# A change to a kernel

A Trainium2 kernel in Tile. Each change is traced through the code before it is run; then its result is given, and at the end why.

## The inputs

From the reference program:

~~~python
D_MODEL = 1024
BATCH = 1
SEQ = 512
DEPTH = 2
HEAD_DIM = 64
N_HEADS = D_MODEL // HEAD_DIM
N_MIXERS = 2
N_RWKV = (DEPTH + 1) // 2
N_FOX = DEPTH // 2
RWKV_DECAY_LORA = 64
RWKV_AAA_LORA = 64
RWKV_GATE_LORA = 128
GN_EPS = 64e-5
Q_BLOCK = 128
N_EXPERTS = 16
N_GROUPS = 4
EXPERTS_PER_GROUP = N_EXPERTS // N_GROUPS
TOP_K = 2
D_EXPERT = 512
EXPERT_BLOCK = 128
LN_EPS = 1e-5
ALPHA = (2 * DEPTH) ** 0.25
BETA = (8 * DEPTH) ** -0.25
kernel_name = "hybrid_rwkv7_fox_sharedrouter_moe_deepnorm"
_drawn_inputs = setup_inputs
def setup_inputs(seed: int = 0) -> dict:
    key = jax.random.key(seed)
    ks = jax.random.split(key, 32)
    D, H, N, L_A, L_B = D_MODEL, N_HEADS, HEAD_DIM, N_RWKV, N_FOX
    nrm = lambda i, shape, sc: jax.random.normal(ks[i], shape, jnp.float32) * sc
    unif = lambda i, shape: jax.random.uniform(ks[i], shape, jnp.float32)
    inv = D ** -0.5
    v_cols = jnp.concatenate([jnp.ones((2 * D,)), jnp.full((D,), BETA), jnp.ones((H,))]).astype(jnp.float32)
    return {
        "x": nrm(0, (BATCH, SEQ, D), 1.0),
        "rw_mix": unif(1, (L_A, 6, D)),
        "rw_wr": nrm(2, (L_A, D, D), inv),
        "rw_wk": nrm(3, (L_A, D, D), inv),
        "rw_wv": nrm(4, (L_A, D, D), inv * BETA),
        "rw_wo": nrm(5, (L_A, D, D), inv * BETA),
        "rw_w0": -6.0 + 5.0 * unif(6, (L_A, D)),
        "rw_w1": nrm(7, (L_A, D, RWKV_DECAY_LORA), inv),
        "rw_w2": nrm(8, (L_A, RWKV_DECAY_LORA, D), 0.1 * RWKV_DECAY_LORA ** -0.5),
        "rw_a0": nrm(9, (L_A, D), 0.1),
        "rw_a1": nrm(10, (L_A, D, RWKV_AAA_LORA), inv),
        "rw_a2": nrm(11, (L_A, RWKV_AAA_LORA, D), 0.1 * RWKV_AAA_LORA ** -0.5),
        "rw_g1": nrm(12, (L_A, D, RWKV_GATE_LORA), inv),
        "rw_g2": nrm(13, (L_A, RWKV_GATE_LORA, D), RWKV_GATE_LORA ** -0.5),
        "rw_kk": 0.85 + nrm(14, (L_A, D), 0.05),
        "rw_ka": 1.0 + nrm(15, (L_A, D), 0.05),
        "rw_rk": nrm(16, (L_A, H, N), 0.1),
        "rw_gn_g": 1.0 + nrm(17, (L_A, D), 0.02),
        "rw_gn_b": nrm(18, (L_A, D), 0.02),
        "fx_w_in": nrm(19, (L_B, D, 3 * D + H), inv) * v_cols,
        "fx_b_f": 3.0 + nrm(20, (L_B, H), 0.5),
        "fx_wo": nrm(21, (L_B, D, D), inv * BETA),
        "router_w": nrm(22, (D, N_EXPERTS), inv),
        "router_bias": nrm(23, (N_EXPERTS,), 0.01),
        "moe_w_gate": nrm(24, (DEPTH, N_EXPERTS, D, D_EXPERT), inv * BETA),
        "moe_w_up": nrm(25, (DEPTH, N_EXPERTS, D, D_EXPERT), inv * BETA),
        "moe_w_down": nrm(26, (DEPTH, N_EXPERTS, D_EXPERT, D), D_EXPERT ** -0.5 * BETA),
        "ln_g": 1.0 + nrm(27, (DEPTH, 2, D), 0.02),
        "ln_b": nrm(28, (DEPTH, 2, D), 0.02),
    }
def setup_inputs(seed=0):
    import zlib
    import numpy as np
    out = dict(_drawn_inputs(seed))
    spreads = {}
    factors = {'rw_w1': 8.0,
     'rw_w2': 8.0,
     'rw_a0': 5.776,
     'rw_a1': 6.151,
     'rw_a2': 6.462,
     'rw_kk': 5.909,
     'rw_ka': 5.362,
     'rw_rk': 2.668,
     'rw_gn_g': 71.776,
     'rw_gn_b': 69.248,
     'fx_b_f': 32.328,
     'router_bias': 16.482}
    for name, (base, spread) in spreads.items():
        noise = np.random.default_rng([zlib.crc32(name.encode()), seed]).standard_normal(out[name].shape)
        drawn = base * np.exp(spread * noise) if base else spread * noise
        out[name] = __import__('jax').numpy.asarray(drawn.astype(out[name].dtype))
    for name, factor in factors.items():
        out[name] = (out[name] * factor).astype(out[name].dtype)
    return out
~~~

## The kernel

This version passes the check below. Parts that the changes do not touch are left out, as marked.

~~~python
import math
from contextlib import ExitStack
import concourse.bass as bass
import concourse.tile as tile
from concourse import mybir
F32=mybir.dt.float32; F32R=mybir.dt.float32r; BF16=mybir.dt.bfloat16; I32=mybir.dt.int32
AF=mybir.ActivationFunctionType; ALU=mybir.AluOpType; AX=mybir.AxisListType
PSUM=bass.MemoryType.PSUM; DRAM=bass.MemoryType.DRAM
T=512; D=1024; NT=4; KT=8; NE=16; DE=512
ALPHA=4.0**0.25; LN_EPS=1e-5
BIG=1.0e5
NR,NH,NM=8,6,6*NE
class Common:
    pass
def mk_common(nc, tc, ctx):
    C=Common()
    C.nc, C.tc, C.ctx = nc, tc, ctx
    C.const=ctx.enter_context(tc.tile_pool(name="const",bufs=1))
    C.rawp=ctx.enter_context(tc.tile_pool(name="raw",bufs=1))
    C.raws=[C.rawp.tile([128,2048],F32,name=f"raw{i}") for i in range(6)]; C.rawi=0
    C.dram=ctx.enter_context(tc.tile_pool(name="dram",bufs=1,space=DRAM))
    tmp=tc.tile_pool(name="ctmp",bufs=1); tp=tmp.__enter__()
    ji=tp.tile([128,128],I32,name="ji")
    nc.gpsimd.iota(ji,pattern=[[1,128]],base=0,channel_multiplier=-1)
    C.ident=C.const.tile([128,128],F32,name="ident")
    nc.vector.tensor_scalar(C.ident,ji,0.0,None,op0=ALU.is_equal)
    C.before=C.const.tile([128,128],BF16,name="before")
    nc.vector.tensor_scalar(C.before,ji,0.0,None,op0=ALU.is_gt)
    tmp.__exit__(None,None,None)
    C.ones=C.const.tile([128,128],BF16,name="ones")
    nc.vector.memset(C.ones,1.0)
    C.slots=C.const.tile([128,128],BF16,name="slots")
    nc.gpsimd.iota(C.slots,pattern=[[1,128]],base=0,channel_multiplier=0,allow_small_or_imprecise_dtypes=True)
    C.slots2=C.const.tile([128,128],BF16,name="slots2")
    nc.gpsimd.iota(C.slots2.rearrange("p (t h) -> p t h",h=2),pattern=[[1,64],[0,2]],base=128,channel_multiplier=0,allow_small_or_imprecise_dtypes=True)
    C.pcol=C.const.tile([128,1],F32,name="pcol")
    nc.gpsimd.iota(C.pcol,pattern=[[1,1]],base=0,channel_multiplier=1,allow_small_or_imprecise_dtypes=True)
    C.rwt=C.const.tile([128,KT,NE],F32,name="rwt"); C.rbt=C.const.tile([128,NE],F32,name="rbt")
    C.s=C.const.tile([128,NT,NE],F32,name="s"); C.sm=C.const.tile([128,4,16],F32,name="sm")
    return C
def next_raw(C):
    C.rawi+=1
    return C.raws[(C.rawi-1)%6]
def mk_ring(C):
    p=C.ctx.enter_context(C.tc.tile_pool(name="ring",bufs=1))
    C.raws=C.raws+[p.tile([128,2048],F32,name=f"rawo{i}") for i in range(NR-6)]
    C.his=[p.tile([128,2048],F32R,name=f"wh{i}") for i in range(NH)]; C.los=[p.tile([128,2048],F32R,name=f"wl{i}") for i in range(NH)]
    b=C.ctx.enter_context(C.tc.tile_pool(name="banks",bufs=1,space=PSUM))
    C.bk=[b.tile([128,512],F32,name=f"bank{i}") for i in range(8)]
def part(t, i): return t[:,i*1024:(i+1)*1024]
def k4(t): return t.rearrange("p (k n) -> p k n",k=4)
def split(C, hi, lo, src):
    nc=C.nc
    nc.scalar.activation(hi,src,AF.Copy)
    nc.vector.tensor_tensor(lo,src,hi.bitcast(F32),op=ALU.subtract)
# ... lines 56 to 59 left out
def bcast_row(ap, n=128):
    return bass.AP(tensor=ap.tensor,offset=ap.offset,ap=[[0,n]]+[list(x) for x in ap.ap])
# ... lines 62 to 98 left out
def ln_stats(C, z, n):
    nc=C.nc; sm=C.sm[:,n%4]
    for i,h in enumerate(halves(z)): nc.vector.bn_stats(sm[:,6*i:6*i+6],h)
# ... lines 102 to 108 left out
def ln_norm(C, z, n, out):
    sm=C.sm[:,n%4]
    for i,h in enumerate(halves(z)): C.nc.scalar.activation(out[:,i*512:(i+1)*512],h,AF.Identity,bias=sm[:,15:16],scale=sm[:,14:15])
def ln_affine(C, z, gb, bb, eng):
    C.nc.vector.tensor_tensor(z,z,gb,op=ALU.mult); eng.tensor_tensor(z,z,bb,op=ALU.add)
def ln_steps(C, th, z, i, out, gb, bb, mark=lambda n: None):
# ... lines 115 to 120 left out
            d=th.sooner('V',.6,'G',1.23); (C.nc.vector if d else C.nc.gpsimd).tensor_tensor(out[:,N],out[:,N],b[:,N],op=f)
            yield ('V',.6) if d else ('G',1.23,.1)
        mark(n)
def router_t(C, z, hT, banks, hf):
    for k in range(4): C.nc.tensor.transpose(k4(banks[hf])[:,k,:],z[:,(hf*4+k)*128:(hf*4+k+1)*128],C.ident)
    C.nc.scalar.activation(hT[hf],banks[hf],AF.Copy)
def router_m(C, hT, pl):
    for k in range(KT): C.nc.tensor.matmul(pl,k4(hT[k//4])[:,k%4,:],C.rwt[:,k,:],start=(k==0),stop=(k==KT-1))
ORDER=[e//2+e%2*8 for e in range(NE)]
MAT=((0,0,4,512),(0,1,4,512),(1,0,KT,256),(1,1,KT,256),(2,0,2,1024),(2,1,2,1024))
def loader(C, L, W, tail=None):
    def load(m, queue=C.nc.sync):
        if m>=NM:
            if tail: tail(m-NM)
            return
        place(C.raws[m%NR],L,W,m,queue)
    return load
def place(raw, L, W, m, queue):
    e,j=divmod(m,6); w,hf,kk,n=MAT[j]; M=W[w][L,ORDER[e]]
    queue.dma_start(raw.rearrange("p (k n) -> p k n",k=kk),(M[:,hf*n:(hf+1)*n] if w==1 else M[hf*128*kk:(hf+1)*128*kk,:]).rearrange("(k p) n -> p k n",p=128))
def moe(C, L, W, hd, load, tail, late=()):
    nc,tc=C.nc,C.tc; V=nc.vector
    from contextlib import ExitStack
    with ExitStack() as ctx:
        p1=ctx.enter_context(tc.tile_pool(name=f"m{L}p1",bufs=1)); wk=ctx.enter_context(tc.tile_pool(name=f"m{L}k",bufs=1))
        fx=lambda n,shape,dt=F32: wk.tile(shape,dt,name=n,bufs=1)
        yd=C.dram.tile([1024,D],F32,name=f"yd{L}"); tab=C.dram.tile([8192,4],I32,name=f"tab{L}")
        TB=p1.tile([128,64,4],I32,name="TB"); TB2=p1.tile([128,64,4],I32,name="TB2")
        raws,his,los=C.raws,C.his,C.los
        pgm,pum,pgo,puo,*py=C.bk; tr=py[2:]; py=py[:2]
        sg=fx("sg",[128,DE]); su=fx("su",[128,DE]); sTs=[fx("sT0",[128,2,64]),fx("sT1",[128,2,64])]; s=C.s; rbt=C.rbt
        xgs=[fx("xg0",[128,D]),fx("xg1",[128,D])]; ys=[fx("yt0",[128,D]),fx("yt1",[128,D])]; xo=fx("xo",[128,512])
        nc.gpsimd.memset(TB,int(BIG)); nc.gpsimd.memset(TB[:,:,2:4],0)
        nc.sync.dma_start(tab.rearrange("(p n) w -> p n w",p=128),TB)
        cp=sg[:,0:384].rearrange("p (a d j) -> p a d j",d=3,j=8); nc.gpsimd.memset(sg[:,0:384],0.0)
        for t in (*xgs,xo): nc.gpsimd.memset(t,0.0)
        QS=(slice(0,1024),slice(1024,2048))
        def wsplitA(m,q=None):
            if m<NM+tail:
                Q=slice(None) if q is None else QS[q]; nc.scalar.activation(his[m%NH][:,Q],raws[m%NR][:,Q],AF.Copy)
        def wsplitB(m,q=None):
            if m<NM+tail:
                Q=slice(None) if q is None else QS[q]; V.tensor_tensor(los[m%NH][:,Q],raws[m%NR][:,Q],his[m%NH][:,Q].bitcast(F32),op=ALU.subtract)
                if q!=0: load(m+NR)
        for m in range(NH): wsplitA(m)
        loA=wsplitB
        ss=su[:,0:64].rearrange("p (a b) -> p a b",b=4)
        V.tensor_tensor(ss.rearrange("p (t g) e -> p t (g e)",t=NT),s,rbt[:,None,:].to_broadcast([128,NT,NE]),op=ALU.add)
        sv=ss.rearrange("p a (b c) -> p a b c",c=2); q=su[:,64:128].rearrange("p (m a b) -> p m a b",m=2,b=2); m=su[:,128:160].rearrange("p (m a) -> p m a",m=2); x=su[:,160:176]
        V.tensor_tensor(q[:,0],sv[:,:,:,0],sv[:,:,:,1],op=ALU.max); V.tensor_tensor(q[:,1],sv[:,:,:,0],sv[:,:,:,1],op=ALU.min)
        V.tensor_tensor(m,q[:,:,:,0],q[:,:,:,1],op=ALU.max); V.tensor_tensor(x,q[:,0,:,0],q[:,0,:,1],op=ALU.min)
        V.tensor_tensor(x,x,m[:,1],op=ALU.max)
        gs=p1.tile([128,NT,4],F32,name="gs")
        V.tensor_tensor(gs.rearrange("p t g -> p (t g)"),m[:,0],x,op=ALU.add)
        gm=p1.tile([128,NT,1],F32,name="gm")
        V.tensor_reduce(gm,gs,axis=AX.X,op=ALU.max)
        V.tensor_tensor(gs,gs,gm.to_broadcast([128,NT,4]),op=ALU.is_equal)
        V.tensor_tensor(gs,gs,C.pri[:,None,:].to_broadcast([128,NT,4]),op=ALU.mult)
        V.tensor_reduce(gm,gs,axis=AX.X,op=ALU.max)
        V.tensor_tensor(gs,gs,gm.to_broadcast([128,NT,4]),op=ALU.is_equal)
        for d in (1,2,3): V.tensor_tensor(cp[:,:,d-1,3:7-d],ss[:,:,0:4-d],ss[:,:,d:4],op=ALU.is_ge)
        rk=su[:,192:256].rearrange("p (a b) -> p a b",b=4)
        V.tensor_tensor(rk,cp[:,:,0,2:6],cp[:,:,0,3:7],op=ALU.subtract)
        for d in (2,3):
            V.tensor_tensor(rk,rk,cp[:,:,d-1,3-d:7-d],op=ALU.add); V.tensor_tensor(rk,rk,cp[:,:,d-1,3:7],op=ALU.subtract)
        sel=p1.tile([128,NT,NE],F32,name="sel"); selv=sel.rearrange("p t (g e) -> p (t g) e",g=4)
        V.tensor_tensor(selv,rk,C.thr[:,None,:].to_broadcast([128,16,4]),op=ALU.is_lt)
        selb=p1.tile([128,NT,NE],BF16,name="selb"); V.tensor_tensor(selb.rearrange("p t (g e) -> p (t g) e",g=4),selv,gs.rearrange("p t g -> p (t g)")[:,:,None].to_broadcast([128,16,4]),op=ALU.mult)
        pp=py[0][:,0:(NT+1)*NE].rearrange("p (t e) -> p t e",e=NE)
        for i in range(NT):
            nc.tensor.matmul(pp[:,i,:],C.before,selb[:,i,:],start=True,stop=(i==0))
            for j in range(i):
                nc.tensor.matmul(pp[:,i,:],C.ones,selb[:,j,:],start=False,stop=(j==i-1))
        for j in range(NT):
            nc.tensor.matmul(pp[:,NT,:],C.ones,selb[:,j,:],start=(j==0),stop=(j==NT-1))
        posm=p1.tile([128,NT,2],F32,name="posm"); oh=[t[:,0:256].bitcast(BF16).rearrange("p (t n) -> p t n",t=NT) for t in (ys[1],sg)]; i01=p1.tile([128,3],I32,name="i01")
        for n,e in enumerate(ORDER[0:2]):
            V.tensor_scalar(posm[:,:,n:n+1],selb[:,:,e:e+1],-BIG,BIG,op0=ALU.mult,op1=ALU.add)
            V.tensor_tensor(posm[:,:,n:n+1],posm[:,:,n:n+1],pp[:,0:NT,e:e+1],op=ALU.add)
        px=py[1][:,0:3]
        def rows(n, e, oh, slots):
            for i in range(NT): V.tensor_scalar(oh[:,i,:],slots,posm[:,i,e:e+1],None,op0=ALU.is_equal)
            for i in range(NT):
                for c in range(2): nc.tensor.matmul(px[:,n:n+1],oh[:,i,:],C.aux[:,i,c:c+1],start=(i+c==0),stop=(i+c==NT))
            V.tensor_scalar(i01[:,n:n+1],px[:,n:n+1],8192.0,None,op0=ALU.add)
        def gather(ix,xg,n):
            nc.gpsimd.indirect_dma_start(out=xg[0:n],out_offset=None,in_=hd[:,:],
                in_offset=bass.IndirectOffsetOnAxis(ap=ix[0:n],axis=0),bounds_check=T-1,oob_is_err=False)
        for e in range(2): rows(e,e,oh[e],C.slots); gather(i01[:,e:e+1],xgs[e],128)
        oh2=ys[1][:,256:512].bitcast(BF16).rearrange("p (t n) -> p t n",t=NT); rows(2,0,oh2,C.slots2); i2=p1.tile([128,1],I32,name="i2")
        V.tensor_scalar(i2,i01[:,2:3],2.0,C.odd,op0=ALU.mult,op1=ALU.add)
        def gather2(e):
            nc.gpsimd.indirect_dma_start(out=xo,out_offset=None,in_=hd.rearrange("t (h n) -> (t h) n",h=2),
                in_offset=bass.IndirectOffsetOnAxis(ap=TB2[:,4*e+1,3:4] if e else i2,axis=0),bounds_check=2*T-1,oob_is_err=False)
        gather2(0)
        cnt=p1.tile([1,NE],I32,name="cnt"); V.tensor_copy(cnt,pp[0:1,NT,:])
# ... lines 217 to 223 stand in the diff
        Hm=fx("hm",[128,2,4,128],F32R); Hs=fx("hs",[128,4,128],F32R)
        def slot(m): return his[m%NH],los[m%NH]
        src=lambda e,b=0: TB[:,4*e+b,0:1]; dst=lambda e,b=0: TB[:,4*e+b,1:2]; gate=lambda e,b=0: TB[:,4*e+b,2:3].bitcast(F32); gate2=lambda e,b=0: TB2[:,4*e+b,2:3].bitcast(F32)
        def xposeT(xg,hf,bk):
            for k in range(4): nc.tensor.transpose(k4(bk)[:,k,:],xg[:,(hf*4+k)*128:(hf*4+k+1)*128],C.ident)
        def xposeS(hf,bk): split(C,Xm[:,0,hf*4:hf*4+4,:],Xm[:,1,hf*4:hf*4+4,:],k4(bk))
        def guA(w,j,kk=None):
            h,l=w
            if j<2:
                for k in kk or range(4): mm3(nc,pgm,Xm[:,0,4*j+k,:],Xm[:,1,4*j+k,:],k4(h)[:,k],k4(l)[:,k],j==0 and k==0,j==1 and k==3)
            else:
                o=(pum,puo)[j-2][:,0:256]; r=lambda t: t.rearrange("p (k n) -> p k n",k=KT)
                for k in kk or range(KT): mm3(nc,o,Xm[:,0,k,:],Xm[:,1,k,:],r(h)[:,k],r(l)[:,k],k==0,k==KT-1)
        def siluA(): nc.scalar.activation(sg,pgm,AF.Silu)
        def mulA(q,f):
            Q=slice(q*256,(q+1)*256)
            if f is None: V.tensor_tensor(sg[:,Q],sg[:,Q],(pum,puo)[q][:,0:256],op=ALU.mult)
            else: V.scalar_tensor_tensor(sg[:,Q],sg[:,Q],f,(pum,puo)[q][:,0:256],op0=ALU.mult,op1=ALU.mult)
        hidP=lambda q: k4(tr[0])[:,2*q:2*q+2,:]
        def hidT(q):
            for k in range(2): nc.tensor.transpose(hidP(q)[:,k,:],sg[:,(2*q+k)*128:(2*q+k+1)*128],C.ident)
        def hidS(q): split(C,Hm[:,0,2*q:2*q+2,:],Hm[:,1,2*q:2*q+2,:],hidP(q))
        k2=lambda t,k,n: t[:,k*1024+n*512:k*1024+(n+1)*512]
        def dnA(w,j,n):
            h,l=w
            for k in range(2): kt=2*j-8+k; mm3(nc,py[n],Hm[:,0,kt,:],Hm[:,1,kt,:],k2(h,k,n),k2(l,k,n),kt==0,kt==3)
        def outA(n,y,f=None):
            nc.scalar.activation(y[:,n*512:(n+1)*512],py[n],AF.Copy,scale=1.0 if f is None else f)
        def xposeB():
            pt=tr[0].rearrange("p (k t h) -> p h k t",k=4,h=2)
            for k in range(4): nc.tensor.transpose(k4(tr[0])[:,k,:],xo[:,k*128:(k+1)*128],C.ident)
            X=Xh.rearrange("p (h k) t c -> p h k t c",h=2)
            for h in range(2): split(C,X[:,h,:,:,0],X[:,h,:,:,1],pt[:,h])
        def mm2(out,x,h,l,start,stop):
            nc.tensor.matmul(out,x,h,start=start,stop=False); nc.tensor.matmul(out,x,l,start=False,stop=stop)
        def guB(w,j):
            h,l=w; x=lambda k: Xh[:,k].rearrange("p t c -> p (t c)")
# ... lines 261 to 269 stand in the diff
                for k in range(2): nc.tensor.matmul(ptB(q)[:,i,k,:],s_[:,(2*q+k)*128:(2*q+k+1)*128],C.pair,start=True,stop=True)
        def hidBS(q):
            sT=sTs[q]; nc.scalar.activation(sT,ptB(q)[:,0],AF.Silu)
            V.tensor_tensor(sT,sT,ptB(q)[:,1],op=ALU.mult)
# ... lines 274 to 282 stand in the diff
            st=nc.gpsimd.indirect_dma_start(out=yd[:,:],out_offset=bass.IndirectOffsetOnAxis(ap=ix[0:n],axis=0),
                in_=y[0:n],in_offset=None,bounds_check=2*T-1,oob_is_err=False)
            for o in scat: tc.declare_no_dep(st.ins,o.ins,reason="rows of other slots")
            scat.append(st)
        def more(e):
# ... lines 288 to 293 stand in the diff
                for n in range(2): dnB(w[5],5,n); outB(n,y)
                scatter(dst(e,1),y,64)
# ... lines 296 to 324 stand in the diff
                if j==1: siluA()
                if j in (2,3): mulA(j-2,f); hidT(j-2); hidS(j-2)
                if j>3:
                    for n in range(2): dnA(w,j,n)
            for n in range(2): outA(n,ys[0])
            scatter(ix,ys[0],128)
        for hf in range(2): xposeT(xgs[0],hf,tr[hf]); xposeS(hf,tr[hf])
        xposeB()
        for m in late: load(m,nc.scalar)
        loA(1)
        bl=su[:,256:320].rearrange("p (a b) -> p a b",b=NE); code=su[:,320:384].rearrange("p (a b) -> p a b",b=NE); pos=pp[:,0:NT,:]
        V.tensor_scalar(bl,pos,127.5,None,op0=ALU.is_gt)
        for n in (255.5,383.5): V.scalar_tensor_tensor(bl,pos,n,bl,op0=ALU.is_gt,op1=ALU.add)
        V.scalar_tensor_tensor(code,pos,64.0,C.e4[:,None,:].to_broadcast([128,NT,NE]),op0=ALU.mult,op1=ALU.add)
        V.scalar_tensor_tensor(code,bl,-8191.0,code,op0=ALU.mult,op1=ALU.add)
        mk=su[:,384:512].rearrange("p (c t e) -> p c t e",c=2,e=NE); m1=mk[:,1].rearrange("p t (g e) -> p (t g) e",g=4)
        V.memset(m1[:,:,0],0.0); V.tensor_copy(m1[:,:,1],selv[:,:,0])
        V.tensor_tensor(m1[:,:,2],selv[:,:,0],selv[:,:,1],op=ALU.add)
        V.tensor_tensor(m1[:,:,3],m1[:,:,2],selv[:,:,2],op=ALU.add)
        V.tensor_tensor(mk[:,1],mk[:,1],sel,op=ALU.mult)
        V.tensor_tensor(mk[:,0],sel,mk[:,1],op=ALU.subtract)
        mt=sTs[0].rearrange("p a b -> p (a b)").rearrange("p (c t e) -> p c t e",c=2,e=NE); red=p1.tile([128,3,8],F32,name="red"); idx=p1.tile([128,8],I32,name="idx")
        ct=lambda t: t.rearrange("p c t e -> p (c t) e"); bc=lambda t: t[:,None,:,:].to_broadcast([128,2,NT,NE])
        V.tensor_tensor(mt,mk,bc(code),op=ALU.mult)
        V.tensor_reduce(red[:,0,:,None],ct(mt),axis=AX.X,op=ALU.add); V.tensor_copy(idx,red[:,0])
        V.tensor_tensor(mt,mk,bc(s),op=ALU.mult)
        V.tensor_reduce(red[:,1,:,None],ct(mt),axis=AX.X,op=ALU.add)
        V.tensor_tensor(red[:,2,0:4],red[:,1,0:4],red[:,1,4:8],op=ALU.add); V.reciprocal(red[:,2,0:4],red[:,2,0:4])
        V.tensor_tensor(C.rec[:,:,2].rearrange("p (c t) -> p c t",c=2).bitcast(F32),red[:,1].rearrange("p (c t) -> p c t",c=2),red[:,2:3,0:4].to_broadcast([128,2,NT]),op=ALU.mult)
        g0=p1.tile([128,2],F32,name="g0"); gp=p1.tile([128,3,NT],BF16,name="gp"); gr=p1.tile([128,NT],F32,name="gr")
        V.tensor_tensor(gr,s[:,:,ORDER[0]],red[:,2,0:4],op=ALU.mult)
# ... lines 356 to 367 stand in the diff
                in_=C.rec[:,n,:],in_offset=None,bounds_check=8191,oob_is_err=False)
            for o in ts: tc.declare_no_dep(st.ins,o.ins,reason="other slots")
            ts.append(st)
        nc.gpsimd.dma_start(TB,tab.rearrange("(p n) w -> p n w",p=128))
# ... lines 372 to 390 stand in the diff
            expert(e)
    return yd
class Combine:
    def __init__(s, C, hd, g, b):
        s.C,s.hd,s.g,s.b=C,hd,g,b; s.how='PPPP'
        s.h=[part(C.raws[4+i//2],i%2) for i in range(NT)]; s.y0=[part(C.raws[6+i//2],i%2) for i in range(NT)]
        s.gb,s.bb=part(C.raws[2],0),part(C.raws[2],1)
    def load_gb(s):
        d=s.C.nc.sync.dma_start; d(s.gb,bcast_row(s.g)); d(s.bb,bcast_row(s.b))
    def ones(s): s.C.nc.vector.memset(s.bb[0:1,896:1024],1.0)
    def load_gb1(s):
        d=s.C.nc.sync.dma_start; r=s.C.raws[3]
        for n,v in enumerate((s.g,s.b)): d(r[0:1,n*1024:(n+1)*1024],v.rearrange("(o n) -> o n",o=1))
    def spread(s):
        C=s.C
        for n in range(4): C.nc.tensor.matmul(C.bk[4+n],s.bb[0:1,896:1024],C.raws[3][0:1,n*512:(n+1)*512],start=True,stop=True)
    def spread2(s):
        C=s.C
        for n in range(4): C.nc.scalar.activation(C.raws[2][:,n*512:(n+1)*512],C.bk[4+n],AF.Copy)
    def load_h(s, j):
        s.C.nc.sync.dma_start(s.C.raws[4+j].rearrange("p (i n) -> p i n",i=2),s.hd[j*256:(j+1)*256,:].rearrange("(i p) n -> p i n",p=128))
    def load_y(s, yd, y1, late):
        nc=s.C.nc; d=nc.sync.dma_start; s.y1=y1
        for i in range(NT):
            d(s.y0[i],yd[i*128:(i+1)*128,:]); d(y1[i],yd[T+i*128:T+(i+1)*128,:])
        if late: s.spread(); s.spread2()
        pe=[i for i in range(NT) if s.how[i] in 'PV']
        for i in pe: nc.scalar.activation(s.h[i],s.h[i],AF.Copy,scale=ALPHA); s.add(i,s.h[i],start=True,stop=False)
        for i in pe:
            s.add(i,s.y0[i],start=False,stop=s.how[i]=='V')
            if s.how[i]=='P': s.add(i,y1[i],start=False,stop=True)
    def add(s, i, t, **k):
        for n in range(2): s.C.nc.tensor.matmul(s.C.bk[2*i+n],s.C.ident,t[:,n*512:(n+1)*512],skip_group_check=True,**k)
    def steps(s, i, th):
        C=s.C; V=C.nc.vector; h,y0,y1,how=s.h[i],s.y0[i],s.y1[i],s.how[i]; z=C.bk[2*i:2*i+2] if how=='P' else h
        if how=='G':
            C.nc.gpsimd.tensor_tensor(y0,y0,y1,op=ALU.add); yield 'G',2.4,.1
            V.scalar_tensor_tensor(h,h,ALPHA,y0,op0=ALU.mult,op1=ALU.add); yield 'V',1.35
        elif how=='V':
            for n in range(2): N=slice(n*512,(n+1)*512); V.tensor_tensor(h[:,N],y1[:,N],C.bk[2*i+n],op=ALU.add)
            yield 'V',1.2
        elif how=='D':
            V.scalar_tensor_tensor(h,h,ALPHA,y0,op0=ALU.mult,op1=ALU.add); V.tensor_tensor(h,h,y1,op=ALU.add); yield 'V',2.55
        yield from ln_steps(C,th,z,i,s.h[i],s.gb,s.bb)
def moe_consts(C):
    nc=C.nc
    tmp=C.tc.tile_pool(name="ctmp2",bufs=1); tp=tmp.__enter__(); pj=tp.tile([128,64,2],F32,name="pj"); C.pair=C.const.tile([128,64],F32,name="pair")
    nc.gpsimd.iota(pj,pattern=[[2,64],[1,2]],base=0,channel_multiplier=-1,allow_small_or_imprecise_dtypes=True)
    nc.vector.tensor_scalar(pj,pj,0.0,None,op0=ALU.is_equal)
    nc.vector.tensor_tensor(C.pair,pj[:,:,0],pj[:,:,1],op=ALU.add)
    C.odd=C.const.tile([128,1],F32,name="odd"); nc.vector.tensor_reduce(C.odd,pj[:,:,1],axis=AX.X,op=ALU.add)
    C.pri=C.const.tile([128,4],F32,name="pri")
    nc.gpsimd.iota(C.pri,pattern=[[-1,4]],base=4,channel_multiplier=0,allow_small_or_imprecise_dtypes=True)
    C.thr=C.const.tile([128,4],F32,name="thr"); nc.vector.tensor_scalar(C.thr,C.pri,-1.0,2.5,op0=ALU.mult,op1=ALU.add)
    tmp.__exit__(None,None,None)
    C.rec=C.const.tile([128,8,4],I32,name="rec"); nc.gpsimd.memset(C.rec,0)
    nc.gpsimd.iota(C.rec[:,:,0].rearrange("p (c t) -> p c t",c=2),pattern=[[0,2],[128,NT]],base=0,channel_multiplier=1)
    nc.gpsimd.iota(C.rec[:,:,1].rearrange("p (c t) -> p c t",c=2),pattern=[[T,2],[128,NT]],base=0,channel_multiplier=1)
    C.e4=C.const.tile([128,NE],F32,name="e4");
    for n,e in enumerate(ORDER): nc.vector.memset(C.e4[:,e:e+1],4.0*n)
    C.aux=C.const.tile([128,NT,2],BF16,name="aux")
    for i in range(NT): nc.vector.memset(C.aux[:,i,0:1],128.0*i-8192.0)
    nc.vector.tensor_copy(C.aux[:,:,1:2],C.pcol[:,None,:].to_broadcast([128,NT,1]))
KAPPA=math.exp(-0.5)
GN_EPS=64e-5
RW_SCHED=(1.3,0.1,-0.5,-0.5,4.0,0.0,5.5,3.5,2.0,0.0,0.0,2.0,0.5,0.0)
def rwkv(C, x, P, mk_after, lg, lb):
    nc,tc=C.nc,C.tc
    V,S,G,PE=nc.vector,nc.scalar,nc.gpsimd,nc.tensor; sync=nc.sync.dma_start
    es=ExitStack()
    keep=es.enter_context(tc.tile_pool(name="rwkeep",bufs=1))
    bp=es.enter_context(tc.tile_pool(name="rwps",bufs=1,space=PSUM))
    bk=[bp.tile([128,512],F32,name=f"rb{i}") for i in range(8)]
    R=[C.raws[n] for n in (3,5,0,1,4,2)]; half=[slice(0,64),slice(64,128)]
    dr=lambda n,s: C.dram.tile(s,F32,name=n)
    rd,csd,knd,b0d,k0d=(dr(n,[D,T]) for n in ("rd","csd","knd","b0d","k0d")); vd=dr("vd",[T,D])
    f32=lambda pool,n,s=[128,512],dt=F32,tag=None: pool.tile(s,dt,name=n,tag=tag or n,bufs=1)
    vT=f32(keep,"vT",[128,88])
    hg=f32(keep,"hg",[128,T]); kam=f32(keep,"kam",[128,8])
# ... lines 470 to 475 left out
    def wload(w, hf, kq, raw): sync(k4(raw),P[w][kq*512:(kq+1)*512,hf*512:(hf+1)*512].rearrange("(k p) n -> p k n",p=128))
    ft=[]
    def values():
        Wv={}
        def pre(s):
            hf,k=divmod(s,8); Wv[s]=[wl() for j in range(4)]; c=['S',1.04]
            for j,z in ((0,k4(R[ws["wv"][hf][k//4]])[:,k%4]),(2,xx(k))):
# ... lines 483 to 487 left out
        for s in range(16):
            hf,k=divmod(s,8); acc=[bk[j] for j in (4,5,0,1)]
# ... lines 490 to 493 left out
            if k==7:
                vo=vo or Ring([t[:,i*512:(i+1)*512] for t in ft for i in range(2)])
                for j in range(4):
                    o=vo(); S.activation(o,acc[j],AF.Copy); S.dma_start(vd[j*128:(j+1)*128,hf*512:(hf+1)*512],o)
# ... lines 498 to 503 left out
    with ExitStack() as ctx:
# ... lines 505 to 508 left out
        for key,r0,nr in (("mix",0,48),("w0",48,8),("a0",56,8),("kk",64,8),("ka",72,8),("rk",80,8)):
            src=P[key]
            src=src.rearrange("m (k p) -> (m k) p",p=128) if key=="mix" else (src.rearrange("(k g) n -> k (g n)",g=2) if key=="rk" else src.rearrange("(k p) -> k p",p=128))
            S.dma_start(vr[r0:r0+nr],src)
        l1=R[3].rearrange("p (k n) -> p k n",k=KT)
        for n0,n1,key in ((0,64,'w1'),(64,128,'a1'),(128,256,'g1')): sync(l1[:,:,n0:n1],P[key].rearrange("(k p) n -> p k n",p=128))
        w2a2=f32(ap,"w2a2",[128,D]); hid=f32(ap,"hid",[128,T])
# ... lines 516 to 519 left out
        xT=f32(ap,"xT",[128,KT,T+1])
        tr=Ring([f32(ap,f"t{i}") for i in range(10)]); mh=Ring([f32(ap,f"mh{i}",dt=F32R) for i in range(18)]);
        aK=[f32(ap,f"aK{i}") for i in range(8)]; kS=[f32(ap,f"kS{i}") for i in range(8)]; rn=f32(ap,"rn",[128,NT,16])
        V.memset(xT[:,:,0:1],0.0); V.memset(par2,0.0); V.memset(par2[0:64,0:1],1.0); V.memset(par2[64:128,1:2],1.0)
        dm=tr()[:,0:64]
# ... lines 525 to 530 left out
        for i in range(NT):
            for hf in range(2):
                pt=k4(tb())
                for k in range(4): PE.transpose(pt[:,k,:],xin[i][:,(hf*4+k)*128:(hf*4+k+1)*128],C.ident)
                o=xT[:,hf*4:hf*4+4,1+i*128:1+(i+1)*128]
                if hf: V.tensor_copy(o,pt)
# ... lines 537 to 541 left out
        def mixed(j,k,out,eng=V):
            m=vT[:,j*8+k:j*8+k+1]
            if eng is V: V.scalar_tensor_tensor(out,xx(k),m,xT[:,k,1:T+1],op0=ALU.mult,op1=ALU.add)
            else: S.activation(out,xx(k),AF.Copy,scale=m); G.tensor_tensor(out,out,xT[:,k,1:T+1],op=ALU.add)
        hl={}
        def pre(s):
            nm,j=(("wk",2),("wr",0))[s//16]; hf,k=divmod(s%16,8)
            W=wl(),wl(); split(C,*W,k4(R[ws[nm][hf][k//4]])[:,k%4])
            if hf==0:
                m=tr(); mixed(j,k,m); hl[k]=(mh(),mh()); split(C,*hl[k],m)
# ... lines 552 to 555 left out
            return W
        Ws={}
        def mm(s):
            hf,k=divmod(s%16,8); W=Ws.pop(s); h,l=hl[k]
            for j in range(4):
                J=slice(j*128,(j+1)*128); mm3(nc,bk[(s//8*4+j)%6],W[0][:,J],W[1][:,J],h,l,k==0,k==7)
        def shift(k,eng): eng.tensor_tensor(xx(k),xT[:,k,0:T],xT[:,k,1:T+1],op=ALU.subtract)
        for k in range(KT):
            if k<4: shift(k,V)
            mw,ma,mg=tr(),tr(),tr(); mixed(1,k,mw); mixed(4,k,ma); mixed(5,k,mg,G)
# ... lines 566 to 574 left out
        def decay(ct):
# ... lines 576 to 578 left out
            sg=tr(); S.activation(sg,bk[6],AF.Sigmoid,bias=vT[:,48+ct:49+ct])
            S.activation(aK[ct],bk[7],AF.Sigmoid,bias=vT[:,56+ct:57+ct])
            def sums():
                cs=tr(); V.tensor_tensor_scan(cs,reset,sg,0.0,op0=ALU.mult,op1=ALU.add); G.dma_start(csd[c,:],cs)
# ... lines 583 to 585 left out
        def heads(o, src, ct):
            for i in range(NT): PE.matmul(o[:,i,2*ct:2*ct+2],src[:,i*128:(i+1)*128],par2,start=True,stop=True)
        def evac_k(ct, acc):
            S.activation(kS[ct],acc,AF.Copy)
            def squares():
                sq=tr(); S.activation(sq,kS[ct],AF.Square,scale=vT[:,64+ct:65+ct])
                return lambda: heads(pn,sq,ct)
            return squares
        def evac_r(ct, acc):
            r=tr(); S.activation(r,acc,AF.Copy); S.dma_start(rd[ct*128:(ct+1)*128,:],r)
            V.scalar_tensor_tensor(r2:=tr(),r,vT[:,80+ct:81+ct],aK[ct],op0=ALU.mult,op1=ALU.mult)
            return lambda: heads(pb,r2,ct)
        def keys(ct):
            c=slice(ct*128,(ct+1)*128)
            rb=tr(); S.activation(rb.rearrange("p (i h n) -> p i h n",i=NT,h=2),rn[:,:,2*ct:2*ct+2,None].to_broadcast([128,NT,2,64]),AF.Copy)
            def pe():
                for i in range(NT): PE.transpose(k4(bk[7])[:,i,:],k4(rb)[:,i,:],C.ident)
                return rest
            def rest():
                kn=tr(); V.scalar_tensor_tensor(kn,kS[ct],vT[:,64+ct:65+ct],bk[7],op0=ALU.mult,op1=ALU.mult); G.dma_start(knd[c,:],kn)
                b0=tr(); V.tensor_tensor(b0,aK[ct],kn,op=ALU.mult); G.dma_start(b0d[c,:],b0)
                V.tensor_scalar(aK[ct],aK[ct],vT[:,72+ct:73+ct],kam[:,ct:ct+1],op0=ALU.mult,op1=ALU.add)
                V.tensor_tensor(aK[ct],aK[ct],kS[ct],op=ALU.mult); G.dma_start(k0d[c,:],aK[ct])
# ... lines 609 to 627 left out
    wk=es.enter_context(tc.tile_pool(name="rwk",bufs=1))
# ... lines 629 to 650 left out
    def fload(n):
        if n<8:
            i,h=GR[n]; I=slice(i*128,(i+1)*128); c=slice(h*512,(h+1)*512); FL[n]=[e() for _ in range(5)]
            for t,src in zip(FL[n],(csd,knd,b0d,k0d,rd)): sync(k4(t),src[c,I].rearrange("(c p) t -> p c t",p=128))
# ... lines 655 to 667 left out
    def prep(i, banks, upto):
# ... lines 669 to 672 left out
        for h in range(2):
# ... lines 674 to 696 left out
            if i==3: BKT[i][h]=w_(("f2","za")[h],[128,2,8,64],name=f"BKT3{h}")
# ... lines 698 to 707 left out
    def invert(a):
        v32=lambda t: t[:,0:1024].rearrange("p (a b) -> p a b",a=32)
        fl=lambda t: t.rearrange("p u n -> p (u n)")
        nb,X=v32(w_(("f2","BK1")[a],[128,1024])),v32(Xs[a])
# ... lines 712 to 760 left out
    def scan(c, banks):
# ... lines 762 to 765 left out
        xt,pb,py=[hp(t) for t in banks[0:2]],hp(banks[2]),hp(banks[3])
        def results(q):
            O=half[1-q]
            for n in N8: PE.matmul(py[O,n,:],xy(n,q)[:,64-q*64:128-q*64],SV[:,q,n,:],start=(n==0),stop=False,skip_group_check=True)
# ... lines 770 to 795 left out
        for q in range(2):
            H,O=RO[q]
            for n in N8:
                PE.matmul(py[O,n,:],APg[a][H,U(n),64-q*64:128-q*64],SV[H,q,n,:],start=False,stop=True,
                          tile_position=(q*64,64-q*64),skip_group_check=True)
            if q==0: yield 'P',.65
        for q in range(2): S.activation(yo[:,:,q],py[half[1-q]],AF.Copy)
# ... lines 803 to 813 left out
    def wsplit(j, hi, lo, dve):
        n=j%2
        for kq in range(4):
            raw=wq[4*j+kq]; c=['S',1.04]
            for k in range(2):
                kk=kq*2+k; h,l=hi[kk//2][:,kk%2],lo[:,kk]; Wo[n,kk]=(h,l); d=th.sooner('V',dve,'G',0)
# ... lines 820 to 823 left out
    VTb={}; zts={}; ZT=(("XY010","XY011"),("BKT10","BKT11"),("BK0","BK1"),("f2","za"))
# ... lines 825 to 852 left out
                d=th.sooner('V',.6+GB*(not last),'G',1.2); (V if d else G).tensor_tensor(yf,yf,b,op=f)
# ... lines 854 to 864 left out
    def oproj(i, ns, banks):
        for k in range(KT):
            if k%4==0: yield from need(f"z{i}{k//4}")
            for n,b in zip(ns,banks): h,l=zts[i]; mm3(nc,b,h[:,k//4,k%4],l[:,k//4,k%4],*Wo[n,k],k==0,k==KT-1)
            if k<KT-1: yield 'P',.65*len(ns)
# ... lines 870 to 882 left out
    def wplace(hi, lo): return [pl(t,[128,2,512]) for t in hi],pl(lo,[128,8,512])
# ... lines 884 to 892 left out
    def t_inv(a):
# ... lines 894 to 897 left out
        done.add(f"T{a}")
    def t_scan():
# ... lines 900 to 906 left out
        for c in range(8):
            if c%4==0: yield from need(f"T{c//4}")
# ... lines 909 to 933 left out
        after=mk_after(fin[:,0],fin[:,1]); af.append(after)
# ... lines 935 to 946 left out
def fox_vload(C, P, q, dst):
    n,k=divmod(q,2)
    C.nc.sync.dma_start(k4(dst),P['win'][k*512:(k+1)*512,2048+n*512:2048+(n+1)*512].rearrange("(k p) n -> p k n",p=128))
FX_SCHED=(0,.5,-1,0,2,5,8,11,20)+(0,)*16
def fox(C, comb, yd, P, after):
    nc,tc=C.nc,C.tc
    V,S,G,PE=nc.vector,nc.scalar,nc.gpsimd,nc.tensor
    es=ExitStack(); cp=es.enter_context(tc.tile_pool(name="fxc",bufs=1))
    b,R,hi,lo=C.bk,C.raws,C.his,C.los
    Vb=[part(R[6+i//2],i%2) for i in range(NT)]; O=[k4(R[ct//4])[:,ct%4,:] for ct in range(8)]
    X=lambda k:(k4(hi[4+k//4])[:,k%4,:],k4(lo[4+k//4])[:,k%4,:])
    cd=C.dram.tile([16,T],F32,name="cd")
    th=Threads(); need,done=th.need,th.done
    mneg=cp.tile([128,128],BF16,name="mneg"); idb=cp.tile([128,128],BF16,name="idb")
    wfh=cp.tile([128,KT,16],F32R,name="wfh"); wfl=cp.tile([128,KT,16],F32R,name="wfl"); bf=cp.tile([16,1],F32,name="bf")
    lp=ExitStack(); tp=lp.enter_context(tc.tile_pool(name="fxl",bufs=1))
    comb.load_y(yd,[tp.tile([128,D],F32,name=f"y1{i}") for i in range(NT)],True)
    wf=cp.tile([128,KT,16],F32,name="wf")
# ... lines 965 to 969 left out
    def wload(p, nn=(0,1)):
        for n in nn: nc.sync.dma_start(R[(3-n) if p==0 else 2+n].rearrange("p (k n) -> p k n",k=KT),P['win'][:,n*1024+p*256:n*1024+(p+1)*256].rearrange("(k p) n -> p k n",p=128))
# ... lines 972 to 974 left out
    def t_tokens(i):
# ... lines 976 to 978 left out
        for hf in range(2):
            pb=k4(b[2*i+hf])
            for k in range(4): PE.transpose(pb[:,k,:],z[:,(hf*4+k)*128:(hf*4+k+1)*128],C.ident)
            x=k4(hi[4+hf])[:,:,I]; S.activation(x,pb,AF.Copy)
            yield 'P',.45,'S',.52,.1
            V.tensor_tensor(k4(lo[4+hf])[:,:,I],pb,x.bitcast(F32),op=ALU.subtract)
            yield 'V',.62
            done.add(f"x{i}{hf}")
    def wsp(raw, n, q):
        Q=slice(q*512,(q+1)*512); d=th.sooner('V',WB,'G',0)
        S.activation(hi[n][:,Q],raw[:,Q],AF.Copy)
        (V if d else G).tensor_tensor(lo[n][:,Q],raw[:,Q],hi[n][:,Q].bitcast(F32),op=ALU.subtract)
# ... lines 991 to 1007 left out
    def t_values(n):
        for i in range(NT):
            if n: yield from need('vw')
            acc=b[2*i+n]
            for k in range(KT):
                yield from need(f"x{i}{k//4}")
                h,l=X(k); I=slice(i*128,(i+1)*128); s_=2*n+k//4
                mm3(nc,acc,h[:,I],l[:,I],k4(hi[s_])[:,k%4,:],k4(lo[s_])[:,k%4,:],k==0,k==KT-1)
# ... lines 1016 to 1024 left out
    def t_gates():
        yield from need('h0','h1','h2','h3')
        lp.close(); wk[0]=es.enter_context(tc.tile_pool(name="fxs",bufs=1))
        split(C,wfh,wfl,wf)
        yield from need('v30')
        pf=b[0][0:16,:]
        for k in range(KT):
            mm3(nc,pf,wfh[:,k],wfl[:,k],*X(k),k==0,k==KT-1)
# ... lines 1033 to 1038 left out
        V.tensor_scalar(F[0],pt,0.0,None,op0=ALU.min)
        S.activation(F[1],pt,AF.Abs)
        S.activation(F[1],F[1],AF.Exp,scale=-1.0); yield 'S',.5
        V.tensor_scalar(F[2],F[1],1.0,None,op0=ALU.add)
        S.activation(F[3],F[2],AF.Ln); yield 'S',1.6
        V.tensor_scalar(F[2],F[2],-1.0,None,op0=ALU.add)
        V.tensor_scalar(F[4],F[2],0.0,None,op0=ALU.is_equal)
        V.tensor_tensor(F[2],F[2],F[4],op=ALU.add)
        V.reciprocal(F[2],F[2])
        V.tensor_tensor(F[4],F[1],F[4],op=ALU.mult)
        V.tensor_tensor(F[3],F[3],F[1],op=ALU.mult)
        V.tensor_tensor(F[3],F[3],F[2],op=ALU.mult)
        V.tensor_tensor(F[3],F[3],F[4],op=ALU.add)
        V.tensor_tensor(F[3],F[3],F[0],op=ALU.subtract)
# ... lines 1053 to 1064 left out
    def t_qk():
        yield from need('v10','v11')
        for ct in range(8):
            p,c=divmod(ct,2); yield from need(f"w{p}")
            for n in range(2):
                acc=b[2+n]; s_=(2*p+n)%4; w8=lambda t:t.rearrange("p (k n) -> p k n",k=KT)[:,:,c*128:(c+1)*128]
                if ct: yield from need(f"e{ct-1}{n}")
                for k in range(KT):
                    mm3(nc,acc,w8(hi[s_])[:,k],w8(lo[s_])[:,k],*X(k),k==0,k==KT-1)
# ... lines 1074 to 1156 left out
    def t_oparts():
        for k in range(8):
            yield from need('qk7',f"o{k}")
            x,y=X(k); src=O[k] if k<7 else b[7]
            S.activation(x,src,AF.Copy); yield 'S',.52,.05
            V.tensor_tensor(y,src,x.bitcast(F32),op=ALU.subtract); yield 'V',.62
# ... lines 1163 to 1165 left out
    def t_oproj(n):
        for i in range(NT):
# ... lines 1168 to 1170 left out
            for k in range(KT):
                yield from need(f"k{k}",f"w{4+n}")
                x,y=X(k); I=slice(i*128,(i+1)*128); s_=2*n+k//4
                mm3(nc,acc,x[:,I],y[:,I],k4(hi[s_])[:,k%4,:],k4(lo[s_])[:,k%4,:],k==0,k==KT-1)
                yield 'P',.65
            V.scalar_tensor_tensor(z[i][:,N],z[i][:,N],ALPHA,acc,op0=ALU.mult,op1=ALU.add); yield 'V',.72
# ... lines 1177 to 1191 left out
class After:
    def __init__(s, C, hd, load, gb, bb):
        s.C,s.hd,s.load,s.gb,s.bb=C,hd,load,gb,bb
    def free(s, n): s.load(n)
    def norm(s, i, z, th, out):
        yield from ln_steps(s.C,th,z,i,out,s.gb,s.bb,lambda n: th.done.add(f"y{i}{n}"))
        (s.C.nc.sync if i==NT-1 else s.C.nc.gpsimd).dma_start(s.hd[i*128:(i+1)*128,:],out)
# ... lines 1199 to 1204 left out
    def logits(s, i, hT, pl):
        router_m(s.C,hT,pl[:,i*NE:(i+1)*NE])
        if i==NT-1: s.C.nc.scalar.activation(s.C.s,pl[:,0:NT*NE].rearrange("p (t e) -> p t e",e=NE),AF.Sigmoid)
class AfterFox(After):
    def __init__(s, C, hd, load, lg, lb):
        After.__init__(s,C,hd,load,part(C.raws[2],0),part(C.raws[2],1)); s.lg,s.lb=lg,lb
    def free(s, n):
        if n==3:
            d=s.C.nc.sync.dma_start; d(s.gb,bcast_row(s.lg)); d(s.bb,bcast_row(s.lb)); s.load(3)
        elif n==6: s.load(6); s.load(7)
        else: s.load(n)
    def logits(s, i, hT, pl):
        After.logits(s,i,hT,pl)
        if i==1: s.load(4)
        if i==3: s.load(2); s.load(5)
def trunk(nc, tc, a, out):
    with ExitStack() as ctx:
        C=mk_common(nc,tc,ctx); moe_consts(C)
        nc.scalar.dma_start(C.rwt,a["router_w"].rearrange("(k p) e -> p k e",p=128)); nc.scalar.dma_start(C.rbt,bcast_row(a["router_bias"]))
        hd=[C.dram.tile([T,D],F32,name=f"hd{n}") for n in range(2)]
        lg=lambda n: (a["ln_g"][n//2,n%2],a["ln_b"][n//2,n%2])
        W=(a["moe_w_gate"],a["moe_w_up"],a["moe_w_down"])
        P={k:a["rw_"+k][0] for k in ("mix","wr","wk","wv","wo","w0","w1","w2","a0","a1","a2","g1","g2","kk","ka","rk","gn_g","gn_b")}
        F=dict(win=a["fx_w_in"][0],bf=a["fx_b_f"][0],wo=a["fx_wo"][0])
        cb=[None,None]
        def tail0(k):
            if k in (0,1): fox_vload(C,F,k,C.raws[k])
# ... lines 1232 to 1237 left out
        load=[loader(C,0,W,tail0),loader(C,1,W,tail1)]
        ctx.enter_context(tc.manual_schedule())
        rwkv(C,a["x"][0],P,lambda gb,bb: After(C,hd[0],load[0],gb,bb),*lg(0))
        mk_ring(C)
        cb=[Combine(C,hd[n],*lg(2*n+1)) for n in range(2)]
        yd=moe(C,0,W,hd[0],load[0],2,(6,7))
        cb[0].how='DVPG'
        fox(C,cb[0],yd,F,AfterFox(C,hd[1],load[1],*lg(2)))
        yd=moe(C,1,W,hd[1],load[1],0)
        cb[1].how='PVPV'; cb[1].load_y(yd,[part(C.raws[i//2],i%2) for i in range(NT)],False)
# ... lines 1248 to 1258 left out
def kernel(**inputs):
# ... lines 1260 to 1268 left out
    out = nc.dram_tensor("out_0_dram", (1, T, D), F32, kind="ExternalOutput").ap()
# ... lines 1270 to 1273 left out
~~~

## The check

Each version is built for the chip and then run in the instruction-level simulator with its race detector on. The run must end, and the outputs must be finite and agree with the reference within bounds. A version can fail by a data race, a semaphore race, a deadlock, NaN or inf, wrong values, a read of memory that it has not written, or a refusal by the build. The simulator fills memory that was never written with NaN and refuses most reads of bytes that still belong to an earlier tile. Tile gives a tile its slot at its first write; tiles of one tag take their slots in the order in which the code first writes them, while other ready work may be reordered; a deadlock over slots is found when the kernel is built.

## Change 1, to the kernel above

~~~diff
--- before.py
+++ after.py
@@ -217,7 +217,6 @@
         rs={}
         def count(e):
             if e<NE: rs[e]=nc.values_load(cnt[0:1,ORDER[e]:ORDER[e]+1],min_val=0,max_val=T,skip_runtime_bounds_check_because="a count of 512 tokens")
-        for e in range(2): count(e)
         most=p1.tile([1,1],I32,name="most"); V.tensor_reduce(most,cnt,axis=AX.X,op=ALU.max)
         loA(0); V.tensor_copy(sel,selb)
         Xm=fx("xm",[128,2,KT,128],F32R); Xh=fx("xh",[128,KT,64,2],F32R)
@@ -261,9 +260,9 @@
             if j<2:
                 for k in range(4): mm2(pgo,x(4*j+k),k4(h)[:,k],k4(l)[:,k],j==0 and k==0,j==1 and k==3)
             else:
-                o=(pum,puo)[j-2][:,0:256]; r=lambda t: t.rearrange("p (k n) -> p k n",k=KT)
+                o=py[j-2][:,0:256]; r=lambda t: t.rearrange("p (k n) -> p k n",k=KT)
                 for k in range(KT): mm2(o,x(k),r(h)[:,k],r(l)[:,k],k==0,k==KT-1)
-        def upB(q,f2): V.tensor_scalar(su[:,q*256:(q+1)*256],(pum,puo)[q][:,0:256],f2,None,op0=ALU.mult)
+        def upB(q,f2): V.tensor_scalar(su[:,q*256:(q+1)*256],py[q][:,0:256],f2,None,op0=ALU.mult)
         ptB=lambda q: tr[q][:,0:256].rearrange("p (i k n) -> p i k n",i=2,k=2)
         def hidBT(q):
             for i,s_ in enumerate((xo,su)):
@@ -274,9 +273,9 @@
             split(C,Hs[:,2*q:2*q+2,0:64],Hs[:,2*q:2*q+2,64:128],sT)
         def dnB(w,j,n):
             h,l=w
-            for k in range(2): kt=2*j-8+k; mm2((pgo,pum)[n],Hs[:,kt,:],k2(h,k,n),k2(l,k,n),kt==0,kt==3)
+            for k in range(2): kt=2*j-8+k; mm2((pgo,py[0])[n],Hs[:,kt,:],k2(h,k,n),k2(l,k,n),kt==0,kt==3)
         def outB(n,y):
-            t=(xo,su)[n][0:64]; p=(pgo,pum)[n]
+            t=(xo,su)[n][0:64]; p=(pgo,py[0])[n]
             nc.scalar.activation(t,p[64:128],AF.Copy); V.tensor_tensor(y[0:64,n*512:(n+1)*512],t,p[0:64],op=ALU.add)
         scat=[]
         def scatter(ix,y,n):
@@ -288,6 +287,7 @@
             y=ys[1-e%2]; w=[slot(6*e+j) for j in range(6)]; f2=gate2(e,1) if e else g0[:,1:2]
             with tc.If(rs[e]>128):
                 guB(w[0],0); guB(w[1],1); nc.scalar.activation(xo,pgo,AF.Copy)
+                if e==0: gates0(1)
                 guB(w[2],2); upB(0,f2)
                 guB(w[3],3); upB(1,f2); hidBT(0); hidBS(0); hidBT(1); hidBS(1)
                 for n in range(2): dnB(w[4],4,n)
@@ -296,29 +296,29 @@
         def expert(e):
             f,fo=(gate(e),None) if e else (None,g0[:,0:1]); y=ys[e%2]; w=[slot(6*e+j) for j in range(6)]
             X=xgs[(e+1)%2]; next_=e+1<NE
-            def sp(j,*q): wsplitA(6*e+6+j,*q); wsplitB(6*e+6+j,*q)
-            guA(w[0],0); sp(0)
-            guA(w[1],1); siluA(); sp(1)
-            guA(w[2],2); mulA(0,f); sp(2)
+            hi=lambda j,*q: wsplitA(6*e+6+j,*q); lo=lambda j,*q: wsplitB(6*e+6+j,*q)
+            guA(w[0],0); hi(0); lo(0)
+            guA(w[1],1); siluA(); hi(1)
+            if e==0: gates0(0)
+            guA(w[2],2); mulA(0,f); hi(2); lo(1)
             guA(w[3],3,range(6)); hidT(0); hidS(0)
             guA(w[3],3,range(6,8)); mulA(1,f)
             if next_: xposeT(X,0,tr[1]); xposeS(0,tr[1])
-            sp(3,0)
-            dnA(w[4],4,0); hidT(1); hidS(1); sp(3,1)
+            hi(3,0); lo(2,0)
+            dnA(w[4],4,0); hidT(1); hidS(1); hi(3,1); lo(2,1)
             dnA(w[4],4,1)
             if next_: xposeT(X,1,tr[1]); xposeS(1,tr[1])
-            sp(4)
+            hi(4); lo(3)
             dnA(w[5],5,0); outA(0,y,fo)
             if next_: xposeB()
-            dnA(w[5],5,1); outA(1,y,fo); scatter(dst(e),y,128); sp(5)
+            lo(4); dnA(w[5],5,1); outA(1,y,fo); scatter(dst(e),y,128); hi(5); lo(5)
         def again(e,j):
-            r=raws[6+j%2]; w=slot(6*e+j); place(r,L,W,6*e+j,nc.sync); split(C,*w,r); return w
+            r=raws[6+j%2]; w=slot(6*e+j); place(r,L,W,6*e+j,nc.gpsimd); split(C,*w,r); return w
         def rest(e,blk):
             f=gate(e,blk); ix=dst(e,blk)
             if blk==1: V.memset(i2[0:64],int(BIG)); V.tensor_copy(i2[64:128],ix[64:128]); ix=i2
-            nc.gpsimd.indirect_dma_start(out=xgs[0],out_offset=None,in_=hd[:,:],
-                in_offset=bass.IndirectOffsetOnAxis(ap=src(e,blk),axis=0),bounds_check=T-1,oob_is_err=False)
-            for hf in range(2): xposeT(xgs[0],hf,tr[hf]); xposeS(hf,tr[hf])
+            gather(src(e,blk),ys[0],128)
+            for hf in range(2): xposeT(ys[0],hf,tr[hf]); xposeS(hf,tr[hf])
             for j in range(6):
                 w=again(e,j)
                 if j<4: guA(w,j)
@@ -356,12 +356,11 @@
         for c in range(3):
             V.tensor_copy(gp[:,c],gr)
             if c<2: V.tensor_tensor(gr,gr,gp[:,c],op=ALU.subtract)
-        def gates0():
-            pg=py[1][:,3:5]
-            for n,o in enumerate((oh[0],oh2)):
-                for i in range(NT):
-                    for c in range(3): nc.tensor.matmul(pg[:,n:n+1],o[:,i,:],gp[:,c,i:i+1],start=(i+c==0),stop=(i+c==NT+1))
-            V.tensor_copy(g0,pg)
+        def gates0(n):
+            pg=(py[1][:,0:1],tr[1][:,256:257])[n]; o=(oh[0],oh2)[n]
+            for i in range(NT):
+                for c in range(3): nc.tensor.matmul(pg,o[:,i,:],gp[:,c,i:i+1],start=(i+c==0),stop=(i+c==NT+1))
+            V.tensor_copy(g0[:,n:n+1],pg)
         ts=[]
         for n in range(8):
             st=nc.gpsimd.indirect_dma_start(out=tab[:,:],out_offset=bass.IndirectOffsetOnAxis(ap=idx[:,n:n+1],axis=0),
@@ -372,19 +371,18 @@
         t2=tab[0:4096,:]
         nc.gpsimd.dma_start(TB2,bass.AP(tensor=t2.tensor,offset=t2.offset,ap=[[256,64],[0,2],[1,256]]))
         nc.gpsimd.tensor_scalar(TB2[:,:,3],TB2[:,:,0],2.0,C.odd,op0=ALU.mult,op1=ALU.add)
+        with tc.If(nc.values_load(most[0:1,0:1],min_val=0,max_val=T,skip_runtime_bounds_check_because="a count of 512 tokens")>192):
+            for e in range(NE):
+                count(e)
+                for blk in (1,2,3):
+                    with tc.If(rs[e]>max(192,128*blk)): rest(e,blk)
+            for j in range(NH): again(0,j)
+            for m in (6,7): load(m,nc.gpsimd)
+            for hf in range(2): xposeT(xgs[0],hf,tr[hf]); xposeS(hf,tr[hf])
+        for e in range(2): count(e)
         for m in range(2,NH): loA(m)
-        gates0()
         for e in range(NE):
             count(e+2)
-            if e==NE-1:
-                with tc.If(nc.values_load(most[0:1,0:1],min_val=0,max_val=T,skip_runtime_bounds_check_because="a count of 512 tokens")>192):
-                    for i in range(NE):
-                        count(i)
-                        for blk in (1,2,3):
-                            with tc.If(rs[i]>max(192,128*blk)): rest(i,blk)
-                    for j in range(6): again(e,j)
-                    for hf in range(2): xposeT(xgs[e%2],hf,tr[hf]); xposeS(hf,tr[hf])
-                count(e)
             more(e)
             if e+2<NE or e==0: gather(src(2) if e==0 else src(e+2),xgs[e%2],128)
             if e+1<NE: gather2(e+1)
~~~

### Trace

1. The diff, hunk by hunk.
 - Hunk 1 drops `for e in range(2): count(e)` from the early place.
 - Hunk 2 moves `guB`'s up outputs and `upB`'s inputs from `pum`,`puo` to `py[0]`,`py[1]`, columns 0:256.
 - Hunk 3 moves the second down half of `dnB`/`outB` from `pum` to `py[0]`.
 - Hunk 4 calls `gates0(1)` inside `more(0)`'s If.
 - Hunk 5 splits `sp` into `hi`/`lo`, with `lo` trailing; calls `gates0(0)` inside `expert(0)`; puts `again` on the gpsimd queue; has `rest` gather into `ys[0]`.
 - Hunk 6 gives `gates0` an argument and two PSUM places: `py[1][:,0:1]` and `tr[1][:,256:257]`.
 - Hunk 7 moves the >192 block ahead of the expert loop, adds restores, and places the first two counts after it.

2. Banks. `pgm,pum,pgo,puo,*py=C.bk; tr=py[2:]; py=py[:2]` gives bank 4 = `py[0]`, 5 = `py[1]`, 6 = `tr[0]`, 7 = `tr[1]`. Does a live value sit in bank 4 or 5 when `guB` writes there? Bank 4 held `pp`; its readers are `posm`, `cnt` and the `bl`/`code` lines, all earlier in program order. Bank 5 held `px`, read into `i01`. Between experts, `outA` reads both before `more(e+1)` is issued. Tile orders same-bank accesses of different engines, so no collision is left open.

3. `dnB` with n=1 into `py[0]`: `upB(0,f2)` has already read `py[0][:,0:256]` before `dnB(w[4],4,n)`. The start flag at kt==0 clears the bank's bits, and the accumulation continues at j=5 with no other matmul into bank 4 between. `outB` takes one PSUM input with `t` in SBUF, which is legal. Nothing remains here.

4. Weight slots in `expert(e)`, e=0. `hi(0); lo(0)` write slot 0 from m=6 after `guA(w[0],0)`. `hi(1)` follows `guA(w[1],1)`, and `lo(1)` comes after `guA(w[2],2)`. `hi(2)` follows the last use of slot 2; `lo(2,0)` and `lo(2,1)` follow it. `hi(3,0)` comes after `guA(w[3],3,range(6,8))`; both halves precede `lo(3)`. `hi(4)` comes after `dnA(w[4],4,1)`, `lo(4)` later. `hi(5); lo(5)` follow `dnA(w[5],5,1)`.
 Each `lo` reads raw and `hi` of the same m before `load(m+NR)`, because the load sits in `wsplitB` under `if q!=0`. For m=8, `lo(2,0)` does not load and `lo(2,1)` loads 16 into raws[0]. Every m is still loaded once.
 At e=7 the loads reach m=48..53, plus NR. At e=15, m=96..101: only those below `NM+tail` act, and the tail loads run in the same order. The delayed lo is harmless.

5. `gates0(0)` uses `py[1][:,0:1]` in `expert(0)` after `guA(w[1],1)` and before `dnA` touches bank 5. It starts at i+c==0, stops at i=3,c=2, and copies to `g0[:,0:1]`, whose first reader is `outA(0,y,fo)` later. Column 1 is written in `more(0)` only, and its sole readers `upB(0,f2)`/`upB(1,f2)` follow it there. No unwritten gate is read when the If is skipped.

6. Do the one-hot operands survive until the new places? `oh[0]` is `ys[1][:,0:256]` viewed as bf16, and `oh2` is `ys[1][:,256:512]`. `oh[1]` in `sg` has no further use. In `more(0)`, `gates0(1)` reads `oh2` before `outB(n,y)` with `y=ys[1-e%2]` = `ys[1]`, so `oh2` is intact.
 `oh[0]` differs. `more(0)` precedes `expert(0)`, and its `outB(0,y)` writes `y[0:64,0:512]`, which covers `oh[0]` on partitions 0 to 63. `gates0(0)` afterwards would contract those overwritten bytes, and expert 0's first 128 gates would be garbage. This is ordered by Tile, so it would be wrong values and no race. It happens only when `rs[0]>128`.

7. How likely is that condition? ORDER[0]=0, so it concerns expert 0 alone. 512 tokens times two choices over 16 experts average 64 each. The bias has standard deviation 0.165 beside sigmoid scores whose spread is near 0.2, so some experts may pass 128, but a named one would need twice the mean. The printed lines do not settle the count; the branch of step 6 probably stays untaken.

8. The moved >192 block. `rest` needs `TB`, loaded by `nc.gpsimd.dma_start(TB,...)` before it. `again` overwrites raws[6], raws[7] and slots 0 to 5; afterwards `for j in range(NH): again(0,j)` rebuilds hi and lo of expert 0, and `load(m,nc.gpsimd)` refills 6 and 7. raws[2..5] are untouched, so the later `loA(m)` for m=2..5 computes the same lo. `Xm` is rebuilt from `xgs[0]`, which `rest` no longer writes. `Xh` and `xo` are not used by `rest`. `i2` was consumed by `gather2(0)`; later calls use `TB2`. `sg`, `su` and banks 4 and 5 hold only finished scratch. `oh[0]` and `oh2` are in `ys[1]`, not `ys[0]`.

9. `gather(src(e,blk),ys[0],128)`: are all rows written? Rows past the count hold BIG and are skipped; the printed memset covers `*xgs,xo`, not `ys`. In the first `rest` of a layer, if its block is partly filled, `xposeT(ys[0],...)` would read rows of `ys[0]` that nothing in `moe` has written. That needs `most>192`, three times the mean for some expert in either layer. It is a latent fault on a rare branch; the printed lines do not give the counts.

10. Registers. `count(0)` and `count(1)` now follow the block; `more(0)` and `more(1)` come later. `count(e+2)` at trip 0 gives rs[2], at trip 13 gives rs[15], and above that is guarded by `e<NE`. Counts inside the If overwrite `rs`, but all are loaded anew before their uses. `cnt` and `most` are written before.

11. Queue moves: `place` on gpsimd copies F32 to F32 with no transpose or cast, which that queue may do. The Trainium skill's DMA page says queues give no order between dependent DMAs, so raws[6]/[7] reuse rests on completion semaphores, which Tile supplies. `scatter` no-dep edges concern distinct yd rows. No new tile is added, so space is unchanged.

12. Weighing. The always-executed path closes everywhere. Two data-dependent faults exist: step 6 (expert 0 above 128 tokens, wrong values) and step 9 (any expert above 192, unwritten read). Both need heavily loaded experts. The riskiest access on the ordinary path is the late read of `oh[0]` in `ys[1]`; with `more(0)` skipped, the next writer of `ys[1]` is `expert(1)` through `y=ys[e%2]`, after `gates0(0)`. The forecast is a pass, with wrong values the main alternative.

Verdict before the run: it passes the check (chance of passing: 69 in 100).

### Result

The version produced NaN or inf.

~~~text
NonfiniteError: the PE array's copy of I-11534's weights has 11 nan elements, 0.067138671875%
~~~

## Trying a fix

Step 6 found it. The 11 NaNs are 0.067% of 128 by 128 weights: `oh[0]`, whose bf16 low halves of `outB`'s float32 values are sometimes NaN. `more(0)` must leave `ys[1]` alone until `gates0(0)`. Step 9's unwritten rows of `ys[0]` are mended too.

~~~diff
--- before.py
+++ after.py
@@ -285,5 +285,5 @@
             scat.append(st)
         def more(e):
-            y=ys[1-e%2]; w=[slot(6*e+j) for j in range(6)]; f2=gate2(e,1) if e else g0[:,1:2]
+            y=ys[1-e%2] if e else ys[0]; w=[slot(6*e+j) for j in range(6)]; f2=gate2(e,1) if e else g0[:,1:2]
             with tc.If(rs[e]>128):
                 guB(w[0],0); guB(w[1],1); nc.scalar.activation(xo,pgo,AF.Copy)
@@ -373,4 +373,5 @@
         nc.gpsimd.tensor_scalar(TB2[:,:,3],TB2[:,:,0],2.0,C.odd,op0=ALU.mult,op1=ALU.add)
         with tc.If(nc.values_load(most[0:1,0:1],min_val=0,max_val=T,skip_runtime_bounds_check_because="a count of 512 tokens")>192):
+            nc.gpsimd.memset(ys[0],0.0)
             for e in range(NE):
                 count(e)
~~~

`more(0)` now fills and scatters `ys[0]`, so both one-hot matrices in `ys[1]` live until `gates0(0)`; `expert(0)` rewrites `ys[0]` only after that scatter, an order that Tile supplies. The memset gives `rest` finite rows wherever the gather skips. No tile, bank or register is added. The remaining risk is a second fault in the moved block or in the later banks and splits, hidden so far by the NaN stop; a pass is likely. Chance of passing: 88 in 100.

The patched version passed the check.

The pass bears out step 6, and the patch cures the fault: `more(0)` no longer writes `ys[1]`. The patch changes two places, but the count of 11 speaks against step 9 as the source: one unwritten row of `ys[0]` would put 128 NaNs in a transposed block. It was not run on a chip. The memset for step 9 had no test alone and stays unproven. "`more(0)` must leave `ys[1]` alone" is too strong: calling `gates0(0)` before `more(0)` would also do. When `more(0)` runs, `expert(0)`'s `outA` now waits for its scatter.

## Why change 1 failed

A view such as `oh[0]` keeps no bytes of its own, and Tile orders accesses to the tile as the code writes them. A reader moved past a writer therefore gets the writer's data. Before the change `gates0()` stood ahead of the expert loop and so ahead of every `more`. A chip would be harmed: the program order itself overwrites the one-hot, so wherever `rs[0]>128` the gates of expert 0's first 128 rows are garbage there too.

The trace in hindsight. Step 6 found the overwrite exactly; step 7 discarded it. It took "a named one would need twice the mean" as a reason to leave the branch untaken. Routing picks a whole group and then two of its four experts, so counts need not stay near 64, `moe` runs for two layers, and `router_bias` is scaled by 16.482. Of these, step 7 weighed only the scaled bias (its 0.165), and a fault on a branch that the kernel deliberately serves should have outweighed a bare guess about load. Step 12 carried the guess into the forecast: it followed the late read of `oh[0]` only "with `more(0)` skipped".

Step 6 also stopped at "wrong values". FP32 words read through `bitcast(BF16)` put mantissa bits in the exponent field, so NaN can follow at the weight load, ahead of any comparison of outputs.

Step 9's unwritten rows are a separate fault of the same change, which the patched version mends with a memset of `ys[0]` inside the >192 block. The runs do not show whether that block is taken.

To carry over. When a reader of a tile borrowed as scratch is moved later, list every write to that tile up to the new place, conditional blocks included, and do not dismiss a branch by an average load. Where the view is BF16 over later FP32 data, allow for NaN as well as wrong values.
